# A change to a kernel

A Trainium2 kernel in raw Bass. Each change is traced through the code before it is run; then its result is given, and at the end why.

## The inputs

From the reference program:

~~~python
D_MODEL = 1024
BATCH = 1
SEQ = 512
DEPTH = 1
CHUNK = 64
NORM_EPS = 1e-6
N_HEADS_A = 4
HEAD_DIM_A = 128
KEY_DIM_A = N_HEADS_A * HEAD_DIM_A
VAL_DIM_A = N_HEADS_A * HEAD_DIM_A
CONV_WIDTH = 4
CONV_DIM = 2 * KEY_DIM_A + VAL_DIM_A
N_Q_HEADS_B = 8
N_KV_HEADS_B = 2
GQA_GROUP = N_Q_HEADS_B // N_KV_HEADS_B
HEAD_DIM_B = 64
Q_DIM_B = N_Q_HEADS_B * HEAD_DIM_B
KV_DIM_B = N_KV_HEADS_B * HEAD_DIM_B
WINDOW = 128
WINDOW_CHUNKS = WINDOW // CHUNK
IN_PROJ_WIDTHS = (CONV_DIM, VAL_DIM_A, N_HEADS_A, N_HEADS_A, Q_DIM_B, KV_DIM_B, KV_DIM_B, D_MODEL, D_MODEL)
IN_PROJ_DIM = sum(IN_PROJ_WIDTHS)
N_EXPERT_GROUPS = 4
EXPERTS_PER_GROUP = 4
N_EXPERTS = N_EXPERT_GROUPS * EXPERTS_PER_GROUP
TOP_K_IN_GROUP = 2
D_FF_EXPERT = 256
kernel_name = "hybrid_deltanet_swa_hmoe_block"
_drawn_inputs = setup_inputs
def setup_inputs(seed: int = 0) -> dict:
    key = jax.random.key(seed)
    ks = jax.random.split(key, 20)
    f32 = jnp.float32
    L = DEPTH
    def dense(k, shape, fan_in):
        return jax.random.normal(k, shape, f32) * fan_in ** -0.5
    def gain(k, shape):
        return 1.0 + 0.02 * jax.random.normal(k, shape, f32)
    dt = jnp.exp(jax.random.uniform(ks[5], (L, N_HEADS_A), f32, jnp.log(1e-3), jnp.log(1e-1)))
    return {
        "x": jax.random.normal(ks[0], (BATCH, SEQ, D_MODEL), f32),
        "norm_mix_w": gain(ks[1], (L, D_MODEL)),
        "w_in": dense(ks[2], (L, D_MODEL, IN_PROJ_DIM), D_MODEL),
        "conv_w": dense(ks[3], (L, CONV_WIDTH, CONV_DIM), CONV_WIDTH),
        "a_log": jnp.log(jax.random.uniform(ks[4], (L, N_HEADS_A), f32, 1.0, 16.0)),
        "dt_bias": dt + jnp.log(-jnp.expm1(-dt)),
        "delta_norm_w": gain(ks[6], (L, HEAD_DIM_A)),
        "sinks": 0.5 * jax.random.normal(ks[7], (L, N_Q_HEADS_B), f32),
        "w_out_a": dense(ks[8], (L, VAL_DIM_A, D_MODEL), VAL_DIM_A),
        "w_out_b": dense(ks[9], (L, Q_DIM_B, D_MODEL), Q_DIM_B),
        "w_out": dense(ks[10], (L, D_MODEL, D_MODEL), D_MODEL),
        "norm_ffn_w": gain(ks[11], (L, D_MODEL)),
        "w_router_group": dense(ks[12], (L, D_MODEL, N_EXPERT_GROUPS), D_MODEL),
        "b_router_group": 0.01 * jax.random.normal(ks[13], (L, N_EXPERT_GROUPS), f32),
        "w_router_expert": dense(ks[14], (L, D_MODEL, N_EXPERTS), D_MODEL),
        "b_router_expert": 0.01 * jax.random.normal(ks[15], (L, N_EXPERTS), f32),
        "w_gate": dense(ks[16], (L, N_EXPERTS, D_MODEL, D_FF_EXPERT), D_MODEL),
        "w_up": dense(ks[17], (L, N_EXPERTS, D_MODEL, D_FF_EXPERT), D_MODEL),
        "w_down": dense(ks[18], (L, N_EXPERTS, D_FF_EXPERT, D_MODEL), D_FF_EXPERT),
        "norm_final_w": gain(ks[19], (D_MODEL,)),
    }
def setup_inputs(seed=0):
    import zlib
    import numpy as np
    out = dict(_drawn_inputs(seed))
    spreads = {}
    factors = {'norm_mix_w': 2.678,
     'delta_norm_w': 12.297,
     'sinks': 64.0,
     'b_router_group': 54.081,
     'b_router_expert': 38.696,
     'norm_final_w': 8.067,
     'norm_ffn_w': 8.0}
    for name, (base, spread) in spreads.items():
        noise = np.random.default_rng([zlib.crc32(name.encode()), seed]).standard_normal(out[name].shape)
        drawn = base * np.exp(spread * noise) if base else spread * noise
        out[name] = __import__('jax').numpy.asarray(drawn.astype(out[name].dtype))
    for name, factor in factors.items():
        out[name] = (out[name] * factor).astype(out[name].dtype)
    return out
~~~

## The kernel

This version passes the check below. Parts that the changes do not touch are left out, as marked.

~~~python
from contextlib import ExitStack
import numpy as np
import concourse.bass as bass
from concourse import mybir
F32 = mybir.dt.float32
F32R = mybir.dt.float32r
ALU = mybir.AluOpType
ACT = mybir.ActivationFunctionType
AX = mybir.AxisListType
P = 128
D = 1024
S = 512
KT = D // P
TT = S // P
CHUNK = 64
# ... lines 16 to 19 left out
HB, DB = 8, 64
KVB = 2
GRP = HB // KVB
WIN = 2 * CHUNK
# ... lines 24 to 27 left out
NEG = -1.0e30
C_Z = CONV
C_BA = C_Z + KEYS_A
C_QB = C_BA + 2 * HA
C_KV = C_QB + HB * DB
C_GA = C_KV + 2 * KVB * DB
# ... lines 34 to 45 stand in the diff
WARM = 21
# ... lines 47 to 52 stand in the diff
UNITS = NE + OVER
SEQ = [0, 1, 2, 3]
# ... lines 55 to 64 left out
def build(nc, a, out):
# ... lines 66 to 75 left out
    with ctx:
# ... lines 77 to 89 left out
        fm = at("conv_z_F", [P, 16, S], F32, r_main)
# ... lines 91 to 93 left out
        qb = at("attn_q_F", [P, 4, S], F32, r_b)
        kb = at("attn_k_F", [P, S], F32, r_b + 4 * 4 * S)
        vb = at("attn_v_T", [P, TT, P], F32, r_b + 4 * 5 * S)
# ... lines 97 to 99 left out
        gt = [at(f"gates_F{j}", [P, 4, S], F32, o) for j, o in enumerate((r_x, r_x + 8192, r_g + 16384, r_g))]
        r_o = region(4 * TT * D + 64)
        ob_hi = at("oB_hi", [P, 4, S], F32R, r_o)
        ob_lo = at("oB_lo", [P, 4, S], F32R, r_o + 4 * 4 * S)
# ... lines 104 to 106 left out
        v_f = at("attn_v_F", [P, CHUNK + S], F32, r_o)
# ... lines 108 to 123 left out
        vs = at("attn_v_chunk_back_T", [P, TT, P], F32, r_tmp)
        bias = at("alibi_bias", [P, HB, WIN], F32, r_x)
        pb = [at(f"probs{i}", [P, GRP, WIN], F32, r_x + 4096 + 2048 * i) for i in range(4)]
        pt = at("probs_F", [P, 2, GRP, P], F32, r_x + 12288)
        low = at("chunk_low", [P, TT, HA, P], F32, r_g)
# ... lines 129 to 133 left out
        inv = at("inv", [P, TT, HA, P], F32, r_g + 16384)
        d_s, d_x, d_r, d_vn = (at(n_, [P, HA, P], F32, r_b + o) for n_, o in
# ... lines 136 to 205 left out
        ident = new("ident", [P, P])
# ... lines 207 to 212 left out
        invT = [at(f"inv_T{i}", [P, HA, P], F32, o) for i, o in enumerate((r_tmp + 12288, room))]
        mxs, nmx, esk, sms, den = ([at(f"{n_}{i}", [P, GRP], F32, room + 2048 + 64 * q + 32 * i) for i in range(2)]
# ... lines 215 to 237 left out
        before = new("earlier_tokens", [P, P])
# ... lines 239 to 259 left out
        ps = [ctx.enter_context(nc.psum_tensor(f"bank{i}", [P, S], F32)) for i in range(8)]
# ... lines 261 to 272 left out
        proj_ps, proj_evac = sem("proj_ps"), sem("proj_evac")
        side_ps, side_evac, z_done = sem("side_ps"), sem("side_evac"), sem("z_silu_done")
        conv_done, silu_done = sem("conv_done"), sem("silu_done")
        gd_abs, gd_exp, gd_ln, gates_done = sem("gd_abs"), sem("gd_exp"), sem("gd_ln"), sem("gates_done")
        sc_ps, max_done, exp_done = sem("scores_ps"), sem("max_done"), sem("probs_exp")
        normed, pt_ps, pt_done = sem("probs_normed"), sem("probsF_ps"), sem("probsF_done")
        pv_ps = sem("pv_ps")
        ob_hi_done, ob_lo_done = sem("oB_hi_done"), sem("oB_lo_done")
# ... lines 281 to 287 left out
        turn_ps, turned, lx_ps, lx_done = sem("inv_T_ps"), sem("inv_T_done"), sem("low_inv_ps"), sem("low_inv_done")
# ... lines 289 to 328 left out
        def unit_sources(u):
            r = raw[u % RING][:, :].rearrange("p (k n) -> p k n", k=KT)
# ... lines 331 to 342 stand in the diff
                    o = C_Z + 256 * v
                else:
                    o = (C_GA, C_GB)[v % 2] + 256 * ((v - 2) // 2)
                return [(r, w_in[:, :, o:o + 256])]
            if u < U_OUT:
                cs = slice(256 * (u - U_BRANCH), 256 * (u - U_BRANCH + 1))
                out_b = a["w_out_b"][0].rearrange("(g k d) n -> g d k n", g=KVB, k=GRP)
                return [(r[:, 0:4, :], a["w_out_a"][0].rearrange("(k p) n -> p k n", p=P)[:, :, cs])] + \
                       [(r[DB * g:DB * (g + 1), 4:8, :], out_b[g][:, :, cs]) for g in range(KVB)]
            n_, kh = divmod(u - U_OUT, 2)
# ... lines 353 to 362 left out
        def bc_last(ap, n):
            return ap.unsqueeze(2).broadcast_to([ap.shape[0], ap.shape[1], n])
        def head_of(part, i):
            return i // 2, 2 * part + i % 2
        def head_place(h):
            g, j = divmod(h, GRP)
            return GRP * (j // 2) + 2 * g + j % 2
# ... lines 370 to 376 stand in the diff
        def code_units(b):
            if b < EARLY:
# ... lines 379 to 387 left out
        def out_count(n_, kh, t=TT - 1):
            return (TT + 1) * n_ + (t + 2 if kh else 1)
        def wait_used(eng, v):
            if v < U_SIDE:
                eng.wait_ge(proj_ps, 2 * (v + 1))
            elif v < U_BRANCH:
                eng.wait_ge(side_ps, 2 * (v - U_SIDE + 1))
            elif v < U_OUT:
                eng.wait_ge(mg_ps, 4 * (v - U_BRANCH + 1))
            else:
                eng.wait_ge(out_used, out_count(*divmod(v - U_OUT, 2)))
# ... lines 399 to 419 left out
        def place(kind, u, half=1):
# ... lines 421 to 445 left out
            return sum(PRE_STEPS) + sum(sum(v) for v in STEPS[:m]) + sum(STEPS[m][:n_])
        def turn_back_bank(m):
# ... lines 448 to 453 stand in the diff
        def _(sp):
            for t in range(TT):
                sp.dma_start(x[:, t, :], a["x"][0, t * P:(t + 1) * P, :]).then_inc(x_in[t], 16)
            for u in range(UNITS_PRE):
# ... lines 458 to 460 left out
                for dst, src in unit_sources(u):
                    if u == 0:
                        sp.dma_start(dst[:, :, 0:P], src[:, :, 0:P]).then_inc(first_in, 16)
                        dst, src = dst[:, :, P:], src[:, :, P:]
                    sp.dma_start(dst, src).then_inc(raw_in[u % RING], 16)
                if 4 <= u < 8:
                    for r_ in range(2 * (u - 4), 2 * (u - 4) + 2):
# ... lines 468 to 474 stand in the diff
                        sp.dma_start(low_hbm[TT * HA * b:TT * HA * (b + 1), :].rearrange("c (i j) -> i c j", i=BLOCK),
                                     low[bs, :, :, bs].rearrange("p t h j -> p (t h) j")).then_inc(scratch_out, 16)
                    sp.wait_ge(scratch_out, 16 * (TT + P // BLOCK))
# ... lines 478 to 484 stand in the diff
                            c0 = BLOCK * b + HALF * half
                            p0 = 64 * half + TT * HA * b
                            sp.dma_start(inv_hbm[BLOCK * b:BLOCK * (b + 1), :, c0:c0 + HALF].rearrange("i c n -> c i n"),
                                         sub_x[p0:p0 + TT * HA, :, :]).then_inc(scratch_out, 16)
# ... lines 489 to 495 stand in the diff
                    sp.dma_start(ba_raw[:, :, :], w_in[:, :, C_BA:C_BA + 8]).then_inc(small_in, 16)
                    sp.dma_start(dtb[:, :], a["dt_bias"].to_broadcast([P, HA])).then_inc(small_in, 16)
# ... lines 498 to 548 left out
        def _(pool):
            n = [0]
            def link(ins):
                n[0] += 1
                ins.then_inc(pool_step, 1)
                pool.wait_ge(pool_step, n[0])
# ... lines 555 to 564 left out
            nc.gpsimd.tensor_scalar(negm[:, :], tri[:, :], -1.0, -NEG, ALU.add, ALU.mult).then_inc(pool_set, 1)
            nc.gpsimd.iota(dist_i[:, :], pattern=[[-1, WIN]], base=CHUNK, channel_multiplier=1).then_inc(pool_set, 1)
# ... lines 567 to 659 left out
        def _(act):
            n = [0]
            def link(ins):
                n[0] += 1
                ins.then_inc(act_step, 1)
                act.wait_ge(act_step, n[0])
            def split_hi(u):
                act.wait_ge(raw_in[u % RING], raw_value(u))
                if u >= RING:
                    wait_used(act, u - RING)
                act.activation(whi[u % RING][:, :], raw[u % RING][:, :], ACT.Copy).then_inc(hi_done, 1)
# ... lines 671 to 676 left out
            for t in range(TT):
                act.wait_ge(x_in[t], 16)
                link(act.activation(junk[:, :], x[:, t, :], ACT.Square, accum_out=ssq[:, t:t + 1]))
                act.activation(rst[:, t:t + 1], ssq[:, t:t + 1], ACT.Sqrt, scale=1.0 / D, bias=epsb[:, :]).then_inc(ssq_done, 1)
            act.wait_ge(first_in, 16)
            act.activation(kv_(whi[0])[:, 0:KT // 2, 0:P], kv_(raw[0])[:, 0:KT // 2, 0:P], ACT.Copy).then_inc(first_hi, 1)
            act.activation(kv_(whi[0])[:, KT // 2:, 0:P], kv_(raw[0])[:, KT // 2:, 0:P], ACT.Copy).then_inc(hi_done, 1)
            act.wait_ge(cols_done, 1)
            for k in range(KT):
                act.wait_ge(ht_ps, k + 1)
                act.activation(h_hi[:, k, :], ps[k][:, :], ACT.Copy, scale=cols[:, k:k + 1]).then_inc(ht_hi, 1)
            act.wait_ge(raw_in[0], raw_value(0))
            act.activation(kv_(whi[0])[:, :, P:], kv_(raw[0])[:, :, P:], ACT.Copy).then_inc(hi_done, 1)
            act.wait_ge(small_in, 96)
            act.activation(ba_hi[:, :, :], ba_raw[:, :, :], ACT.Copy).then_inc(ba_hi_done, 1)
            split_hi(1)
            def conv_silu(i):
                act.wait_ge(conv_done, i + 1)
                act.activation(fm[:, CONV_ORDER[i], :], cacc[i % 2][:, :], ACT.Silu).then_inc(silu_done, 1)
# ... lines 696 to 704 left out
            def decay_exps(t):
                act.wait_ge(dec_in, t + 1)
                act.activation(dec_l[t % 2][:, :, :], dec_l[t % 2][:, :, :], ACT.Exp, scale=-1.0).then_inc(dec_done, 1)
                act.activation(kq[:, t, :, :], kq[:, t, :, :], ACT.Exp).then_inc(dec_done, 1)
                act.activation(front[t][:, :, :], bank4(2 + t % 2), ACT.Exp).then_inc(dec_done, 1)
            for i in range(ITEMS):
                act.wait_ge(proj_ps, i + 1)
                if i < CONV_ITEMS:
                    act.wait_ge(fills_set, 3)
# ... lines 714 to 725 stand in the diff
                    conv_silu(i - 1)
                if i == 4:
                    act.wait_ge(ba_copied, 1)
                    act.activation(bta[:, :, :], ba_t[:, :, 0:HA], ACT.Sigmoid).then_inc(gates_done, 1)
                    act.activation(ealog[:, :], alog[:, :], ACT.Exp).then_inc(gd_exp, 1)
                    act.wait_ge(gd_abs, 1)
                    link(act.activation(ga3[:, :, :], ga2[:, :, :], ACT.Exp, scale=-1.0))
                    act.activation(ga2[:, :, :], ga3[:, :, :], ACT.Ln, bias=1.0).then_inc(gd_ln, 1)
                if i == 6:
                    act.wait_ge(gsum_sub, 1)
                    act.activation(gexp[:, :, :, :].rearrange("p a t h -> p a (t h)"), gsum[:, :, :], ACT.Exp).then_inc(gexp_done, 1)
                    square_sums(0)
                if i in (8, 9):
                    decay_exps(2 * i - 16)
# ... lines 740 to 787 stand in the diff
                    if f % 2:
                        split_hi(U_SIDE + f // 2 + 2)
            def inv_turned(n_):
                act.wait_ge(turn_ps, n_ + 1)
# ... lines 792 to 798 stand in the diff
            inv_turned(0)
            low_inv(0)
# ... lines 801 to 803 left out
            for m in range(TT):
# ... lines 805 to 809 left out
                act.activation(d_vn[:, :, :], bank4(6), ACT.Copy).then_inc(vn_done, 1)
                if n_ < TT:
                    low_inv(2 * n_)
# ... lines 813 to 819 stand in the diff
                for h in range(HA):
                    ins = act.activation(d_sq[:, h, :], bank4(7)[:, h, :], ACT.Square, accum_out=osq[:, h:h + 1])
# ... lines 822 to 826 left out
            side_copy(SIDE_ITEMS - 1)
            gated_hi(TT - 1)
            split_hi(U_BRANCH + 1)
            act.wait_ge(side_evac, SIDE_ITEMS)
            for j in range(4):
                act.activation(gt[j][:, :, :], gt[j][:, :, :], ACT.Sigmoid).then_inc(sg_done, 1)
                for r in range(2):
                    act.wait_ge(mul_done, 4 * j + 3 + r)
                    act.activation(m_hi[:, 2 * j + r, :], mrg[:, r, :], ACT.Copy).then_inc(mg_hi, 1)
                split_hi(U_BRANCH + 2 + j)
            for u in range(UNITS_PRE - 2, UNITS_PRE):
                split_hi(u)
            def split_expert(kind, u):
                if kind == KIND_D:
# ... lines 841 to 844 left out
                    dst = [down_home(u)[0][:, h, :] for h in range(2)]
                else:
                    if u >= 2:
                        act.wait_ge(gu_ps, u - 1)
                    dst = halves(gu_hi[u % 2], kind)
                for half in range(2):
                    slot, arrived, _ = place(kind, u, half)
                    act.wait_ge(raw_sem(u, slot), arrived)
                    act.activation(dst[half], eraw[slot][:, :], ACT.Copy).then_inc(ehi_done, 1)
            for t in range(TT):
# ... lines 855 to 862 left out
                act.activation(hf[0][:, :, t * P:(t + 1) * P], bank4(4 + t % 3), ACT.Copy).then_inc(hf_act, 1)
# ... lines 864 to 871 left out
            for t in range(TT):
# ... lines 873 to 877 left out
                act.activation(rst[:, t:t + 1], ssq[:, t:t + 1], ACT.Sqrt, scale=1.0 / D, bias=epsb[:, :]).then_inc(rms_root, 1)
# ... lines 879 to 886 left out
            act.activation(gex[:, :, :], gex[:, :, :], ACT.Exp).then_inc(choice_exp, 1)
            act.wait_ge(choice_step, ED_IN)
            act.activation(dif[:, :], dif[:, :], ACT.Exp).then_inc(choice_exp, 1)
            def split_in_hi(u):
# ... lines 891 to 893 left out
                for h in range(2):
                    act.activation(xs_hi[u % 2][:, 4 * h:4 * h + 4, :], bank4(turn_bank_of(u, h)), ACT.Copy).then_inc(xs_hi_done, 1)
# ... lines 896 to 948 left out
        def _(dve):
            n = [0]
            def link(ins):
                n[0] += 1
                ins.then_inc(dve_step, 1)
                dve.wait_ge(dve_step, n[0])
            def split_lo(u):
                s = u % RING
                dve.wait_ge(hi_done, split_count(u))
                dve.tensor_tensor(wlo[s][:, :], raw[s][:, :], whi[s][:, :].bitcast(F32), ALU.subtract).then_inc(lo_done, 1)
# ... lines 959 to 1036 left out
            def decayed_q(t):
                ts = slice(t * P, (t + 1) * P)
# ... lines 1039 to 1041 left out
                dve.tensor_tensor(fm[:, 0:HA, ts], fm[:, 0:HA, ts], front[t][:, :, :], ALU.mult).then_inc(front_done, 1)
            for i in range(ITEMS):
# ... lines 1044 to 1050 left out
                if i == 6:
# ... lines 1052 to 1054 left out
                    dve.tensor_tensor(gsum[:, 1, :], gsum[:, 2, :], gsum[:, 0, :], ALU.subtract).then_inc(gsum_sub, 1)
                    for t in range(TT):
                        row_source(t)
                if i == 7:
                    dve.wait_ge(gexp_done, 1)
                    for t in range(TT):
                        dve.wait_ge(kqs_done, t + 1)
                        dve.tensor_tensor(kd[:, t, :, :], bank4(turn_bank(t, 0)), bc_last(kds[:, t, :], P), ALU.mult).then_inc(kd_done, 1)
# ... lines 1063 to 1093 left out
                if i == 2:
                    dve.wait_ge(pool_set, DIST_SET)
                    link(dve.tensor_copy(dist[:, :], dist_i[:, :]))
                    link(dve.tensor_scalar(dist[CHUNK:, :], dist[CHUNK:, :], -float(CHUNK), None, ALU.add))
                    link(dve.scalar_tensor_tensor(dist_m[:, :], dist[:, :], -1.0, dist[:, :], ALU.mult, ALU.max))
                    for h in range(HB):
                        slope = 2.0 ** (-8.0 * (h + 1) / HB)
                        dve.tensor_scalar(bias[:, head_place(h), :], dist_m[:, :], -slope, None, ALU.mult)
                if i == 3:
                    dve.wait_ge(ba_copied, 1)
                    for t in range(TT):
# ... lines 1105 to 1160 stand in the diff
                dve.wait_ge(v_ps, n_ + 1)
                dve.tensor_tensor(d_v[n_ % 2][:, :, :], bank4(5), bc_last(bv[:, n_, :], P), ALU.mult).then_inc(v_done, 1)
            def level(n_, wide):
                dve.wait_ge(turned, n_ + 1)
                dve.wait_ge(e_ps, 2 * n_ + wide + 1)
                b = 64 if wide else BLOCK
                for q in range(0, P, 2 * b):
                    lo_, up = slice(q, q + b), slice(q + b, q + 2 * b)
                    if not wide:
                        dve.tensor_scalar(inv[up, n_, :, lo_], bank4(4)[up, :, lo_], -1.0, None, ALU.mult)
                    ins = dve.tensor_scalar(invT[n_ % 2][lo_, :, up], bank4(3)[lo_, :, up], -1.0, None, ALU.mult)
                ins.then_inc(level_done, 1)
            def gated_lo(m):
                dve.wait_ge(oa_hi_done, m + 1)
                ts = slice(m * P, (m + 1) * P)
                dve.tensor_tensor(oa_lo[:, :, ts], d_of[:, :, :], oa_hi[:, :, ts].bitcast(F32), ALU.subtract).then_inc(oa_lo_done, 1)
# ... lines 1177 to 1186 left out
            for m in range(TT):
# ... lines 1188 to 1215 left out
                dve.tensor_tensor(d_on[:, :, :], bank4(7), bc_last(ors[:, :], P), ALU.mult).then_inc(on_done, 1)
# ... lines 1217 to 1222 left out
            for j in range(4):
                for r in range(4):
# ... lines 1225 to 1228 left out
                    if r < 2:
                        dve.tensor_tensor(prod[:, h, :], gt[j][:, g_, :], branch_bank(j, r)[:, :], ALU.mult).then_inc(mul_done, 1)
# ... lines 1231 to 1242 left out
            def split_expert_lo(kind, u, halves_=(0, 1)):
                for half in halves_:
                    slot, _, count = place(kind, u, half)
                    dve.wait_ge(ehi_done, count)
                    if kind == KIND_D:
                        dst, hi = down_home(u)[1][:, half, :], down_home(u)[0][:, half, :]
                    else:
                        dst, hi = halves(gu_lo[u % 2], kind)[half], halves(gu_hi[u % 2], kind)[half]
# ... lines 1251 to 1488 left out
        def _(pe):
# ... lines 1490 to 1539 left out
            def k_products(t, q):
                ts = slice(t * P, (t + 1) * P)
# ... lines 1542 to 1545 left out
            for i in range(ITEMS):
# ... lines 1547 to 1557 left out
                if i >= 2:
                    pe.wait_ge(proj_evac, i - 1)
                bank = ps[i % 2]
# ... lines 1561 to 1619 left out
            at_step = [0]
            def side(steps):
                for _ in range(steps):
                    f, k = divmod(at_step[0], KT)
                    at_step[0] += 1
                    u = U_SIDE + f // 2
                    hi, lo = kv_(whi[u % RING]), kv_(wlo[u % RING])
                    cs = slice(P * (f % 2), P * (f % 2 + 1))
                    if k == 0:
                        pe.wait_ge(lo_done, split_count(u))
                        if f >= 2:
                            pe.wait_ge(side_evac, f - 1)
                    ins = three(side_bank(f)[:, :], hi[:, k, cs], lo[:, k, cs], h_hi[:, k, :], h_lo[:, k, :],
# ... lines 1633 to 1687 stand in the diff
                ins.then_inc(turn_ps, 1)
            def v_turn(n_):
# ... lines 1690 to 1721 stand in the diff
            for m in range(TT):
                ts = slice(m * P, (m + 1) * P)
                n_ = m + 1
                more = n_ < TT
                if m:
                    pe.wait_ge(s_done, m)
                    for h in range(HA):
                        ins = pe.matmul(bank4(6)[:, h, :], fm[:, HA + h, ts], d_s[:, h, :], start=True, stop=True)
                    ins.then_inc(ks_ps, 1)
                side(STEPS[m][0])
# ... lines 1732 to 1736 left out
                side(STEPS[m][1])
                pe.wait_ge(level_done, 2 * m + 2)
# ... lines 1739 to 1745 stand in the diff
                ins.then_inc(vn_ps, 1)
                if m:
                    pe.wait_ge(on_done, m)
                    for h in range(HA):
# ... lines 1750 to 1756 stand in the diff
                    pe.wait_ge(v_done, n_ + 1)
                    for h in range(HA):
# ... lines 1759 to 1765 left out
                        pe.wait_ge(oaf_done, m)
                    inv_add(n_, 0)
# ... lines 1768 to 1774 stand in the diff
                side(STEPS[m][5])
                pe.wait_ge(on_done, m + 1)
                for h in range(HA):
                    ins = pe.transpose(bank4(turn_back_bank(m))[:, h, :], d_on[:, h, :], ident[:, :])
                ins.then_inc(oat_ps, 1)
            assert at_step[0] == SIDE_ITEMS * KT
            for j in range(4):
                u = U_BRANCH + j
                hi, lo = kv_(whi[u % RING]), kv_(wlo[u % RING])
                pe.wait_ge(lo_done, split_count(u))
                for r in range(4):
                    cs = slice(P * (r % 2), P * (r % 2 + 1))
                    xh, xl = (ob_hi, ob_lo) if r < 2 else (oa_hi, oa_lo)
                    if j == 0 and r == 2:
                        pe.wait_ge(oa_lo_done, TT)
                    if j == 1:
                        pe.wait_ge(side_evac, SIDE_ITEMS)
# ... lines 1792 to 1798 left out
            def residual_turn(half, t):
# ... lines 1800 to 1805 left out
                for k in range(4):
                    c0 = P * (4 * half + k)
# ... lines 1808 to 1821 left out
            for n_ in range(2):
                for kh in range(2):
# ... lines 1824 to 1829 left out
                    for t in range(TT):
                        ts = slice(t * P, (t + 1) * P)
# ... lines 1832 to 1866 left out
            def row_codes(b):
                pe.wait_ge(hot_done, b + 1)
                u0, n_u = code_units(b)
                for u in range(u0, u0 + n_u):
                    c0 = (u - u0) * (TT if b < EARLY else 2 * TT)
# ... lines 1872 to 1977 left out
~~~

## The check

Each version is built for the chip and then run in the instruction-level simulator with its race detector on. The run must end, and the outputs must be finite and agree with the reference within bounds. A version can fail by a data race, a semaphore race, a deadlock, NaN or inf, wrong values, a read of memory that it has not written, or a refusal by the build. The simulator fills memory that was never written with NaN and refuses most reads of bytes that still belong to an earlier tile. The race detector takes semaphore waits and drains, with what follows from them, as order. Queue order serves between TensorE's matmuls and transposes, except in the row-tile case below; on another engine it does not order a compute instruction's write after an earlier compute instruction's read, whatever the distance. It also counts as data races, when nothing orders them, two engines on one PSUM bank and 32-partition quadrant, reads included; two matmuls from different row tiles of one tiling mode into one bank and quadrant; and two Pool instructions in which different Q7 cores both read or both write the same 16 partitions, the cores being counted from each operand's start partition. A wait on an engine's compute instruction covers its earlier compute instructions. Most reads of SBUF or PSUM bytes last written under another tensor's name are refused, padding included.

## Change 1, to the kernel above

~~~diff
--- before.py
+++ after.py
@@ -34,12 +34,15 @@
 C_GB = C_GA + D
 U = 2048
 RING = 2
-U_SIDE = 9
-U_BRANCH = U_SIDE + 2 + 8
+U_SIDE = 8
+U_Z = U_SIDE + 1
+U_BRANCH = U_Z + 2 + 8
 U_OUT = U_BRANCH + 4
 UNITS_PRE = U_OUT + 4
 ITEMS = 2 * U_SIDE
+Q_SIDE = 2
 Z_ITEMS = KEYS_A // P
+EARLY_SIDE = Q_SIDE + Z_ITEMS
 SIDE_ITEMS = 2 * (U_BRANCH - U_SIDE)
 CONV_ITEMS = CONV // P
 CONV_ORDER = [4, 5, 6, 7, 0, 1, 2, 3, 8, 9, 10, 11]
@@ -47,6 +50,9 @@
 BLOCK = 32
 HALF = BLOCK // 2
 PRE_STEPS = (4, 4, 4, 4, 4)
+ATTN_STEPS = ((3, 6), (2, 3), (3, 3), (2, 3), (2, 3), (2, 3), (2, 3), (2, 2), (2, 2))
+SIDE_COPIED = (1, 3, 4, 6)
+SIDE_SPLIT = (2, 6)
 STEPS = ((4, 4, 6, 4, 4, 4), (4, 4, 6, 4, 4, 4), (4, 4, 6, 4, 4, 4), (4, 2, 4, 6, 6, 8))
 KIND_G, KIND_U, KIND_D = 0, 1, 2
 OVER = 2 * S // P - 1
@@ -331,12 +337,12 @@
             if u < 6:
                 c0 = P * CONV_ORDER[2 * u]
                 return [(r, w_in[:, :, c0:c0 + 256])]
-            if u < 8:
+            if 6 < u <= U_SIDE:
                 q = w_in[:, :, C_QB:C_QB + HB * DB].rearrange("p k (g j c) -> p k j g c", g=KVB, j=GRP)
-                return [(r[:, :, 128 * i + 64 * g:128 * i + 64 * g + 64], q[:, :, 2 * (u - 6) + i, g, :])
+                return [(r[:, :, 128 * i + 64 * g:128 * i + 64 * g + 64], q[:, :, 2 * (u - 7) + i, g, :])
                         for i in range(2) for g in range(KVB)]
             if u < U_BRANCH:
-                v = u - U_SIDE
+                v = u - U_Z
                 if v < 0:
                     o = C_KV
                 elif v < 2:
@@ -370,7 +376,7 @@
         def bank4(i):
             return ps[i][:, :].rearrange("p (h c) -> p h c", h=4)
         def side_bank(f):
-            return ps[f % 2 + (6 if f < Z_ITEMS else 0)]
+            return ps[f % 2 + (6 if f < EARLY_SIDE else 0)]
         def branch_bank(j, r):
             return ps[4 * ((j + 1) % 2) + r]
         EARLY = 5
@@ -448,6 +454,11 @@
             return 4 if m < TT - 1 else 2
         def kq_bank(t):
             return (6, 7, 4, 5)[t]
+        def value_bank(v):
+            return ps[4 + v % 2][:, 0:2 * P].rearrange("p (j q) -> p j q", j=2)
+        def out_b_at(tile, v):
+            part, m = divmod(v, TT)
+            return tile[:, 2 * part:2 * part + 2, m * P:(m + 1) * P]
         def turn_bank(t, q):
             return (4, 5, 2, 3)[t] if q else (2, 3, 6, 7)[t]
         @block.sync
@@ -468,7 +479,7 @@
                         for half in range(2):
                             sp.dma_start(o_rows[P * r_:P * (r_ + 1), S * half:S * (half + 1)],
                                          sub_t[:, :, :].rearrange("p i c -> p (i c)")).then_inc(slots_out, 16)
-                if u == U_SIDE - 1:
+                if u == U_SIDE:
                     sp.wait_ge(low_done, TT)
                     for b in range(P // BLOCK):
                         bs = slice(BLOCK * b, BLOCK * (b + 1))
@@ -478,7 +489,7 @@
                     for half in range(2):
                         sp.dma_start(sub_l[64 * half:64 * half + 64, :, :].rearrange("p i j -> p (i j)"),
                                      low_hbm[:, :]).then_inc(low_in, 16)
-                if u == U_SIDE + 3:
+                if u == U_Z + 3:
                     sp.wait_ge(pool_set, SUB_DONE)
                     for half in range(2):
                         for b in range(P // BLOCK):
@@ -489,7 +500,7 @@
                     sp.wait_ge(scratch_out, 16 * (TT + 3 * (P // BLOCK)))
                     sp.wait_ge(front_done, TT)
                     sp.dma_start(inv[:, :, :, :].rearrange("p t h c -> p (t h) c"), inv_hbm[:, :, :]).then_inc(inv_in, 16)
-                if u == U_SIDE + 4:
+                if u == U_Z + 4:
                     sp.dma_start(rw_raw[:, :, 0:NG], a["w_router_group"][0].rearrange("(k p) n -> p k n", k=KT)).then_inc(x2_in, 16)
                     sp.dma_start(rw_raw[:, :, NG:], a["w_router_expert"][0].rearrange("(k p) n -> p k n", k=KT)).then_inc(x2_in, 16)
                 if u == 1:
@@ -714,12 +725,12 @@
                     if i >= 2:
                         act.wait_ge(conv_done, i - 1)
                     act.activation(xpad[i % 2][:, 3:3 + S], ps[i % 2][:, :], ACT.Copy).then_inc(proj_evac, 1)
-                elif i < 16:
-                    act.activation(qb[:, i - 12, :], ps[i % 2][:, :], ACT.Copy).then_inc(proj_evac, 1)
-                elif i == 16:
+                elif i == 12:
                     act.activation(kb[:, :], ps[i % 2][:, :], ACT.Copy).then_inc(proj_evac, 1)
+                elif i == 13:
+                    act.activation(v_f[:, CHUNK:], ps[i % 2][:, :], ACT.Copy).then_inc(proj_evac, 1)
                 else:
-                    act.activation(v_f[:, CHUNK:], ps[i % 2][:, :], ACT.Copy).then_inc(proj_evac, 1)
+                    act.activation(qb[:, i - 14, :], ps[i % 2][:, :], ACT.Copy).then_inc(proj_evac, 1)
                 if i % 2 == 1 and i < ITEMS - 1:
                     split_hi((i - 1) // 2 + 2)
                 if 1 <= i <= CONV_ITEMS:
@@ -740,48 +751,50 @@
                     decay_exps(2 * i - 15)
                 if i == 11:
                     square_sums(1)
+            split_hi(U_Z)
             act.wait_ge(vt_ps, 1)
             act.activation(vb[:, :, :], bank4(4), ACT.Copy).then_inc(vb_done, 1)
             act.activation(vs[:, :, :], bank4(5), ACT.Copy).then_inc(vb_done, 1)
             def side_copy(f):
                 act.wait_ge(side_ps, f + 1)
-                if f < Z_ITEMS:
-                    dst = fm[:, CONV_ITEMS + f, :]
+                if f < Q_SIDE:
+                    dst = qb[:, 2 + f, :]
+                elif f < EARLY_SIDE:
+                    dst = fm[:, CONV_ITEMS + f - Q_SIDE, :]
                 else:
-                    dst = gt[(f - Z_ITEMS) // 4][:, (f - Z_ITEMS) % 4, :]
+                    dst = gt[(f - EARLY_SIDE) // 4][:, (f - EARLY_SIDE) % 4, :]
                 act.activation(dst, side_bank(f)[:, :], ACT.Copy).then_inc(side_evac, 1)
-            def probs_exp(a_):
-                v, b = a_ % 4, a_ % 2
-                act.wait_ge(max_done, a_ + 1)
+            def probs_exp(v):
+                b = v % 2
+                act.wait_ge(max_done, v + 1)
                 for h in range(GRP):
-                    act.activation(pb[v][:, h, :], pb[v][:, h, :], ACT.Exp, bias=nmx[b][:, h:h + 1],
+                    act.activation(pb[v % 4][:, h, :], pb[v % 4][:, h, :], ACT.Exp, bias=nmx[b][:, h:h + 1],
                                    accum_out=sms[b][:, h:h + 1])
                 act.activation(esk[b][:, :], esk[b][:, :], ACT.Exp).then_inc(exp_done, 1)
-            def probs_turned(a_):
-                act.wait_ge(pt_ps, a_ + 1)
-                if a_ >= 2:
-                    act.wait_ge(pv_ps, a_ // 2)
-                act.activation(pt[:, a_ % 2, :, :], bank4(2 + a_ % 2), ACT.Copy).then_inc(pt_done, 1)
+            def probs_turned(v):
+                act.wait_ge(pt_ps, v + 1)
+                if v >= 2:
+                    act.wait_ge(pv_ps, v - 1)
+                act.activation(pt[:, v % 2, :, :], bank4(2 + v % 2), ACT.Copy).then_inc(pt_done, 1)
+            def out_hi(v):
+                act.wait_ge(pv_ps, v + 1)
+                act.activation(out_b_at(ob_hi, v), value_bank(v), ACT.Copy).then_inc(ob_hi_done, 1)
             probs_exp(0)
-            probs_exp(1)
-            split_hi(U_SIDE + 1)
-            for m in range(TT):
-                for part in range(2):
-                    a_ = 2 * m + part
-                    probs_turned(a_)
-                    if a_ + 2 < 2 * TT:
-                        probs_exp(a_ + 2)
-                    if a_ in (0, 2, 4):
-                        side_copy(a_ // 2)
-                    if a_ == 4:
-                        split_hi(U_SIDE + 2)
-                act.wait_ge(pv_ps, m + 1)
-                act.activation(ob_hi[:, :, m * P:(m + 1) * P], bank4(4 + m % 2), ACT.Copy).then_inc(ob_hi_done, 1)
-            side_copy(Z_ITEMS - 1)
-            split_hi(U_SIDE + 3)
-            copied = [Z_ITEMS]
+            side_copy(0)
+            for v in range(2 * TT):
+                probs_turned(v)
+                if v + 1 < 2 * TT:
+                    probs_exp(v + 1)
+                out_hi(v)
+                if v in SIDE_COPIED:
+                    side_copy(1 + SIDE_COPIED.index(v))
+                if v in SIDE_SPLIT:
+                    split_hi(U_Z + 1 + SIDE_SPLIT.index(v))
+            side_copy(EARLY_SIDE - 1)
+            split_hi(U_Z + 3)
+            copied = [EARLY_SIDE]
             def side_copies(steps):
-                while KT * (copied[0] + 1 - Z_ITEMS) <= steps:
+                while KT * (copied[0] + 1 - EARLY_SIDE) <= steps:
                     f = copied[0]
                     copied[0] += 1
                     side_copy(f)
@@ -792,7 +805,11 @@
                 act.activation(invT[n_ % 2][:, :, :], bank4(2), ACT.Copy).then_inc(turned, 1)
             def low_inv(c):
                 act.wait_ge(lx_ps, c + 1)
-                act.activation(d_x[:, :, :], bank4(2), ACT.Copy).then_inc(lx_done, 1)
+                if c % 2:
+                    act.activation(d_x[0:64, :, 64:], bank4(2)[0:64, :, 64:], ACT.Copy).then_inc(lx_done, 1)
+                else:
+                    act.activation(d_x[0:64, :, 0:64], bank4(2)[0:64, :, 0:64], ACT.Copy)
+                    act.activation(d_x[64:, :, 64:], bank4(2)[64:, :, 64:], ACT.Copy).then_inc(lx_done, 1)
             def gated_hi(m):
                 act.wait_ge(oaf_done, m + 1)
                 act.activation(oa_hi[:, :, m * P:(m + 1) * P], d_of[:, :, :], ACT.Copy).then_inc(oa_hi_done, 1)
@@ -813,7 +830,7 @@
                 if m:
                     gated_hi(m - 1)
                 else:
-                    act.wait_ge(side_evac, Z_ITEMS)
+                    act.wait_ge(side_evac, EARLY_SIDE)
                     act.activation(fm[:, CONV_ITEMS:, :], fm[:, CONV_ITEMS:, :], ACT.Silu).then_inc(z_done, 1)
                 side_copies(steps_at(m, 3))
                 act.wait_ge(o_ps, m + 1)
@@ -1105,56 +1122,57 @@
                         ins = dve.tensor_tensor(ga1[:, t, :], ba_t[:, t, HA:], dtb[:, :], ALU.add)
                     link(ins)
                     dve.scalar_tensor_tensor(ga2[:, :, :], ga1[:, :, :], -1.0, ga1[:, :, :], ALU.mult, ALU.max).then_inc(gd_abs, 1)
-            for v in range(2):
-                ins = dve.memset(pb[v][0:CHUNK, :, 0:CHUNK], NEG)
-            link(ins)
-            def score_max(a_):
-                m, part, v, b = a_ // 2, a_ % 2, a_ % 4, a_ % 2
+            link(dve.memset(pb[0][0:CHUNK, :, 0:CHUNK], NEG))
+            def score_max(v):
+                part, m = divmod(v, TT)
+                p_, b = pb[v % 4], v % 2
                 sink = sinkb[:, :].rearrange("p (g a j) -> p a g j", g=KVB, a=2)[:, part, :, :]
                 by_group = lambda tile: tile[:, :].rearrange("p (g j) -> p g j", g=KVB)
-                dve.wait_ge(sc_ps, m + 1)
-                if a_ >= 2:
-                    dve.wait_ge(normed, a_ - 1)
-                if a_ >= 4:
-                    dve.wait_ge(pt_ps, a_ - 3)
+                if v >= 4:
+                    dve.wait_ge(pt_ps, v - 3)
+                if v == TT:
+                    link(dve.memset(p_[0:CHUNK, :, 0:CHUNK], NEG))
+                dve.wait_ge(sc_ps, v + 1)
+                if v >= 2:
+                    dve.wait_ge(normed, v - 1)
                 for g in range(KVB):
-                    bank = bank4(g)[:, 2 * part:2 * part + 2, :]
+                    bank = bank4(g)[:, 0:2, :]
                     hs = GRP * part + 2 * g
                     for rows_, c0 in (((slice(0, CHUNK), CHUNK), (slice(CHUNK, P), 0)) if not m else ((slice(0, P), 0),)):
-                        ins = dve.scalar_tensor_tensor(pb[v][rows_, 2 * g:2 * g + 2, c0:], bank[rows_, :, c0:], DB ** -0.5,
+                        ins = dve.scalar_tensor_tensor(p_[rows_, 2 * g:2 * g + 2, c0:], bank[rows_, :, c0:], DB ** -0.5,
                                                        bias[rows_, hs:hs + 2, c0:], ALU.mult, ALU.add)
                 link(ins)
-                link(dve.tensor_reduce(mxs[b][:, :], pb[v][:, :, :], AX.X, ALU.max))
+                link(dve.tensor_reduce(mxs[b][:, :], p_[:, :, :], AX.X, ALU.max))
                 link(dve.tensor_tensor(by_group(mxs[b]), by_group(mxs[b]), sink, ALU.max))
                 dve.tensor_scalar(nmx[b][:, :], mxs[b][:, :], -1.0, None, ALU.mult)
                 dve.tensor_tensor(by_group(esk[b]), sink, by_group(mxs[b]), ALU.subtract).then_inc(max_done, 1)
-            def probs_norm(a_):
-                v, b = a_ % 4, a_ % 2
-                dve.wait_ge(exp_done, a_ + 1)
+            def probs_norm(v):
+                p_, b = pb[v % 4], v % 2
+                dve.wait_ge(exp_done, v + 1)
                 link(dve.tensor_tensor(den[b][:, :], sms[b][:, :], esk[b][:, :], ALU.add))
                 link(dve.reciprocal(den[b][:, :], den[b][:, :]))
-                dve.tensor_tensor(pb[v][:, :, :], pb[v][:, :, :], bc_last(den[b][:, :], WIN), ALU.mult).then_inc(normed, 1)
-            def out_lo(m):
-                dve.wait_ge(ob_hi_done, m + 1)
-                ts = slice(m * P, (m + 1) * P)
-                dve.tensor_tensor(ob_lo[:, :, ts], bank4(4 + m % 2), ob_hi[:, :, ts].bitcast(F32), ALU.subtract).then_inc(ob_lo_done, 1)
+                dve.tensor_tensor(p_[:, :, :], p_[:, :, :], bc_last(den[b][:, :], WIN), ALU.mult).then_inc(normed, 1)
+            def out_lo(v):
+                dve.wait_ge(ob_hi_done, v + 1)
+                dve.tensor_tensor(out_b_at(ob_lo, v), value_bank(v), out_b_at(ob_hi, v).bitcast(F32),
+                                  ALU.subtract).then_inc(ob_lo_done, 1)
             score_max(0)
             score_max(1)
-            for a_ in range(2 * TT):
-                probs_norm(a_)
-                if a_ == 0:
-                    split_lo(U_SIDE + 1)
-                if a_ == 6:
-                    split_lo(U_SIDE + 2)
-                if a_ >= 2 and a_ % 2 == 0:
-                    out_lo(a_ // 2 - 1)
-                if a_ + 2 < 2 * TT:
-                    score_max(a_ + 2)
-            out_lo(TT - 1)
-            split_lo(U_SIDE + 3)
-            split = [Z_ITEMS]
+            probs_norm(0)
+            for v in range(2 * TT):
+                if v + 2 < 2 * TT:
+                    score_max(v + 2)
+                if v + 1 < 2 * TT:
+                    probs_norm(v + 1)
+                out_lo(v)
+                if v == 0:
+                    split_lo(U_Z)
+                if v in SIDE_SPLIT:
+                    split_lo(U_Z + 1 + SIDE_SPLIT.index(v))
+            split_lo(U_Z + 3)
+            split = [EARLY_SIDE]
             def side_splits(steps):
-                while KT * (split[0] + 2 - Z_ITEMS) <= steps:
+                while KT * (split[0] + 2 - EARLY_SIDE) <= steps:
                     split_lo(U_SIDE + split[0] // 2 + 2)
                     split[0] += 2
             def v_beta(n_):
@@ -1633,55 +1651,62 @@
                                 k == 0, k == KT - 1)
                     if k == KT - 1:
                         ins.then_inc(side_ps, 1)
-            pe.wait_ge(proj_evac, ITEMS)
+            pe.wait_ge(proj_evac, 14)
             pe.wait_ge(front_done, TT)
             for t in range(TT):
                 pe.transpose(bank4(4)[:, t, :], v_f[:, CHUNK + t * P:CHUNK + (t + 1) * P], ident[:, :])
             for t in range(TT):
                 ins = pe.transpose(bank4(5)[:, t, :], v_f[:, t * P:(t + 1) * P], ident[:, :])
             ins.then_inc(vt_ps, 1)
-            def scores(m):
-                if m:
-                    pe.wait_ge(max_done, 2 * m)
-                for j in range(GRP):
+            def scores(v):
+                part, m = divmod(v, TT)
+                if v:
+                    pe.wait_ge(max_done, v)
+                else:
+                    pe.wait_ge(proj_evac, ITEMS)
+                if part:
+                    pe.wait_ge(side_evac, Q_SIDE)
+                for j in range(2):
                     for g in range(KVB):
                         d = slice(DB * g, DB * (g + 1))
                         for half in range(2):
                             q0 = m * P + CHUNK * half
                             k0 = max(0, q0 - CHUNK)
                             ins = pe.matmul(bank4(g)[CHUNK * half:CHUNK * (half + 1), j, k0 - (q0 - CHUNK):],
-                                            qb[d, j, q0:q0 + CHUNK], kb[d, k0:q0 + CHUNK], start=True, stop=True)
+                                            qb[d, 2 * part + j, q0:q0 + CHUNK], kb[d, k0:q0 + CHUNK], start=True, stop=True)
                 ins.then_inc(sc_ps, 1)
-            def probs_turn(a_):
-                pe.wait_ge(normed, a_ + 1)
-                if a_ >= 2:
-                    pe.wait_ge(pt_done, a_ - 1)
+            def probs_turn(v):
+                pe.wait_ge(normed, v + 1)
+                if v >= 2:
+                    pe.wait_ge(pt_done, v - 1)
                 for h in range(GRP):
-                    ins = pe.transpose(bank4(2 + a_ % 2)[:, h, :], pb[a_ % 4][:, h, :], ident[:, :])
+                    ins = pe.transpose(bank4(2 + v % 2)[:, h, :], pb[v % 4][:, h, :], ident[:, :])
                 ins.then_inc(pt_ps, 1)
-            def weigh_values(m):
-                pe.wait_ge(pt_done, 2 * m + 2)
+            def weigh_values(v):
+                m = v % TT
+                pe.wait_ge(pt_done, v + 1)
                 pe.wait_ge(vb_done, 2)
-                if m >= 2:
-                    pe.wait_ge(ob_lo_done, m - 1)
+                if v >= 2:
+                    pe.wait_ge(ob_lo_done, v - 1)
                 for half in range(2):
                     qs_ = slice(CHUNK * half, CHUNK * (half + 1))
                     for g in range(KVB):
                         d = slice(DB * g, DB * (g + 1))
-                        o = ps[4 + m % 2][d, :].rearrange("p (a j q) -> p a j q", a=2, j=2)[:, :, :, qs_]
-                        ins = pe.matmul(o, (vb if half else vs)[:, m, d], pt[:, :, 2 * g:2 * g + 2, qs_], start=True, stop=True)
+                        ins = pe.matmul(value_bank(v)[d, :, qs_], (vb if half else vs)[:, m, d], pt[:, v % 2, 2 * g:2 * g + 2, qs_],
+                                        start=True, stop=True)
                 ins.then_inc(pv_ps, 1)
             scores(0)
-            side(8)
-            for m in range(TT):
-                if m + 1 < TT:
-                    scores(m + 1)
-                probs_turn(2 * m)
-                side(3)
-                probs_turn(2 * m + 1)
-                side(2)
-                weigh_values(m)
-                side(1)
+            side(ATTN_STEPS[0][0])
+            scores(1)
+            side(ATTN_STEPS[0][1])
+            for v in range(2 * TT):
+                if v + 2 < 2 * TT:
+                    scores(v + 2)
+                probs_turn(v)
+                side(ATTN_STEPS[1 + v][0])
+                weigh_values(v)
+                side(ATTN_STEPS[1 + v][1])
+            assert at_step[0] == EARLY_SIDE * KT
             def inv_turn(n_):
                 for h in range(HA):
                     ins = pe.transpose(bank4(2)[:, h, :], inv[:, n_, h, :], ident[:, :])
@@ -1690,32 +1715,41 @@
                 for h in range(HA):
                     ins = pe.transpose(bank4(5)[:, h, :], fm[:, 2 * HA + h, n_ * P:(n_ + 1) * P], ident[:, :])
                 ins.then_inc(v_ps, 1)
-            def low_inverse(n_):
+            def half_tile(q):
+                return slice(P // 2 * q, P // 2 * (q + 1))
+            def low_inverse(n_, wide):
                 for h in range(HA):
-                    ins = pe.matmul(bank4(2)[:, h, :], low[:, n_, h, :], invT[n_ % 2][:, h, :], start=True, stop=True)
+                    for q in range(1 if wide else 2):
+                        rows_ = half_tile(1 if wide else q)
+                        ins = pe.matmul(bank4(2)[half_tile(q), h, rows_], low[rows_, n_, h, half_tile(q)],
+                                        invT[n_ % 2][rows_, h, rows_], start=True, stop=True)
                 ins.then_inc(lx_ps, 1)
             def inv_add(n_, wide):
                 pe.wait_ge(lx_done, 2 * n_ + wide + 1)
                 if not wide:
                     for h in range(HA):
-                        pe.matmul(bank4(4)[:, h, :], d_x[:, h, :], inv[:, n_, h, :], start=True, stop=True)
+                        for q in range(2):
+                            d = half_tile(q)
+                            pe.matmul(bank4(4)[d, h, d], d_x[d, h, d], inv[d, n_, h, d], start=True, stop=True)
                 for h in range(HA):
-                    ins = pe.matmul(bank4(3)[:, h, :], inv[:, n_, h, :], d_x[:, h, :], start=True, stop=True)
+                    for q in range(1 if wide else 2):
+                        d, cs = half_tile(q), half_tile(1 if wide else q)
+                        ins = pe.matmul(bank4(3)[d, h, cs], inv[d, n_, h, d], d_x[d, h, cs], start=True, stop=True)
                 ins.then_inc(e_ps, 1)
             pe.wait_ge(inv_in, 16)
             pe.wait_ge(pt_done, 2 * TT)
             inv_turn(0)
             side(PRE_STEPS[0] // 2)
-            pe.wait_ge(ob_lo_done, TT)
+            pe.wait_ge(ob_lo_done, 2 * TT)
             v_turn(0)
             side(PRE_STEPS[0] - PRE_STEPS[0] // 2)
             pe.wait_ge(turned, 1)
-            low_inverse(0)
+            low_inverse(0, 0)
             side(PRE_STEPS[1])
             inv_add(0, 0)
             side(PRE_STEPS[2])
             pe.wait_ge(level_done, 1)
-            low_inverse(0)
+            low_inverse(0, 1)
             side(PRE_STEPS[3])
             inv_add(0, 1)
             side(PRE_STEPS[4])
@@ -1739,7 +1773,7 @@
                 if m:
                     pe.wait_ge(r_done, m)
                 else:
-                    pe.wait_ge(side_evac, Z_ITEMS)
+                    pe.wait_ge(side_evac, EARLY_SIDE)
                 src = d_r if m else d_v[0]
                 for h in range(HA):
                     ins = pe.matmul(bank4(6)[:, h, :], invT[m % 2][:, h, :], src[:, h, :], start=True, stop=True)
@@ -1750,7 +1784,7 @@
                         pe.matmul(bank4(7)[:, h, :], fm[:, h, ts], d_s[:, h, :], start=h == 0, stop=False)
                 if more:
                     pe.wait_ge(turned, n_ + 1)
-                    low_inverse(n_)
+                    low_inverse(n_, 0)
                 side(STEPS[m][2])
                 pe.wait_ge(vn_done, m + 1)
                 if more:
@@ -1768,7 +1802,7 @@
                 side(STEPS[m][3])
                 if more:
                     pe.wait_ge(level_done, 2 * n_ + 1)
-                    low_inverse(n_)
+                    low_inverse(n_, 1)
                 side(STEPS[m][4])
                 if more:
                     inv_add(n_, 1)
~~~

### Trace

1. The diff, hunk by hunk.
 - Constants: `U_SIDE` 9→8, `U_Z`=9, `U_BRANCH`=9+2+8=19 (was 19), `ITEMS` 18→16, `Q_SIDE`=2, `EARLY_SIDE`=6, `SIDE_ITEMS`=22.
 - New step tables for the attention stage.
 - `unit_sources`: unit 6 becomes K/V, units 7 and 8 become Q.
 - `side_bank`: banks 6/7 for f<6. New `value_bank` and `out_b_at`.
 - SP: the scratch blocks are keyed by `U_SIDE` and `U_Z`.
 - ACT: item 12→`kb`, 13→`v_f`, 14/15→`qb[0..1]`, side items 0/1→`qb[2..3]`; attention goes one step v=4*part+m at a time; `low_inv` copies halves of bank 2 into `d_x`.
 - DVE: score, norm and out_lo per v; one memset at the start and one at v=4.
 - PE: scores, turn and weigh per v in banks 0/1, 2/3 and 4/5; `low_inverse` and `inv_add` on 64-row tiles in banks 2, 3 and 4.

2. Units. u=6 fails `6 < u`, so v=-3 and o=`C_KV`: 128 K columns, then 128 V columns, matching items 12 and 13. u=7 gives j=0,1 and u=8 gives j=2,3, matching `qb` 0,1 and `2 + f`. Units 9,10 have v=0,1 (z); 11..18 are gates. SP block positions stay at absolute u=8, 12 and 13. Units with four DMAs move from 6,7 to 7,8. `raw_value` is left out, so whether it counts from `unit_sources` is not visible.

3. Step budget. `ATTN_STEPS` sums 9+5+6+5+5+5+5+4+4=48=6·8, so the assert holds. The rest is 20+3·26+30=128=16·8; 48+128=176=22·8.

4. ACT splits. i=1..13 odd give units 2..8, then `split_hi(U_Z)` is 9, v=2 gives 10, v=6 gives 11, afterwards 12. `side_copies` at f=7 gives 8+3+2=13, and f=19 gives 19; unit 20 is explicit. `wait_used` for unit 9 asks for proj_ps 16, for unit 10 side_ps 2, for 11 side_ps 4, for 12 side_ps 6. DVE printed splits: 9 at v=0, 10 at v=2, 11 at v=6, 12 after, then 8+3+2=13. The item-loop part of DVE is left out; it must supply unit 8.

5. Does attention deadlock? PE: scores(0), steps 0-2, scores(1) on max_done 1, steps 3-8. f=0 completes at step 7, so ACT `side_copy(0)` proceeds. DVE finishes score_max(1) and norm(0). PE v=0: scores(2) on max_done 2, turn(0), steps to 11, weigh(0), steps to 14. ACT: turned(0), exp(1), out_hi(0). DVE: score_max(2), norm(1), out_lo(0), split_lo(9). PE v=1: step 16 starts f=2, needing lo of unit 9 and side_evac 1; both are available. ACT v=1 copies f=1, complete at step 15.
 PE v=2: scores(4) waits side_evac 2, given by ACT v=1. Step 24 (f=3) also needs 2. At v=4, step 32 (f=4) needs unit 10 (split at v=2) and side_evac 3 (copied at v=3). ACT v=4 copies f=3, complete at step 31, before weigh(4). At v=6, step 40 needs side_evac 4; the f=4 copy at v=6 needs step 39, done in v=5. v=7 ends at step 48, and then `side_copy(5)`. No cycle.

6. Buffers in attention. scores(v) overwrites banks 0/1 after max_done v. turn(v) reuses bank 2+v%2 after pt_done v-1. weigh(v) reuses bank 4+v%2 after ob_lo_done v-1, and that value follows the ACT read through ob_hi_done. For v=0,1, vb_done 2 closes the old contents. `pt` slot v%2 is rewritten after pv_ps v-1, which is weigh(v-2). `pb[v%4]` is rewritten after pt_ps v-3, which is turn(v-4). `esk`, `nmx` and `sms` of parity b are rewritten after normed v-1, i.e. norm(v-2).

7. Mask. For m=0 only columns 64 on are written for rows 0:64. v=4 reuses `pb[0]`, whose corner holds old probabilities; the memset under `v == TT` follows pt_ps 1 and is linked before the reduce. v=1..3 and 5..7 write all 128 columns. The unwritten PSUM corner is not read. Head indices `GRP * part + 2 * g` match `head_place`.

8. Row tiles in attention. The scores for group g contract rows 64g and write only bank g, so each bank sees one row tile. weigh contracts all 128 rows.

9. Order of `kb` and `v_f` writes. They now come at items 12 and 13 rather than 16 and 17. What else lives at `r_b+8192` and at `r_o` is in left-out lines. `v_f` is read after proj_evac 14, which is item 13's increment. `ob_hi` overlays it, and ACT waits vt_ps first. `qb[0]` was already written at item 12. scores(0) waits proj_evac 16 for `qb[0..1]` and for the bank 0/1 reads.

10. Bank switch. Step 48 writes bank 0 (f=6); probs_turn(7) waited normed 8, which follows max_done 8, so DVE has finished reading. `gt[0]` over `bias` and `pb`: side_ps 7 comes at step 55, after the PE wait on ob_lo_done 8. Banks 6/7 pass to the delta stage after side_evac 6. z goes to `fm` 12..15 with f-Q_SIDE=0..3, before the Silu wait on 6.

11. Half-tile inverse: is any dropped term non-zero? Narrow: `level` uses 32-blocks inside each 64 half; `invT` is block diagonal at 32 then, so rows of the same half suffice. Wide: wanted is [0:64, 64:128]. bank 2 there is the sum over r of low[r,k]·invT[r,j] with j≥64; after the narrow level `invT` is block diagonal at 64, so r in 64:128, which is `rows_ = half_tile(1)`. bank 3 is the sum over k of inv[k,i]·d_x[k,j] with i<64; `inv` has no wide update, so k in 0:64. Both match.

12. Are all bytes read written? Even `low_inv` fills both diagonal quarters of `d_x`; narrow `inv_add` reads just those. Odd fills [0:64, 64:]; wide reads just that. `level` narrow reads stay in diagonal quarters of banks 3 and 4; wide reads [0:64, 64:128]. No stale name or unwritten PSUM is touched. The increment on the second ACT copy covers the first.

13. Row-tile conflicts. The Trainium skill (PSUM) makes two row tiles of one tiling mode in one bank and quadrant, when nothing orders them, a collision. Narrow: q=0 uses rows 0:64 and partitions 0:64, q=1 rows and partitions 64:128, so quadrants are disjoint. Bank 2 wide uses rows 64:128 into partitions 0:64, where narrow used rows 0:64. Between them: lx_ps, lx_done, the wait in `inv_add`, then level_done, so they are ordered. The next tile's narrow write follows lx_done of the wide one and a `turned` wait. Bank 3 wide uses rows 0:64 in the low quadrants, the same tile as narrow. Each matmul is start and stop with nothing open in those banks, so cleared bits harm nothing. lhsT and rhs start at the same partition, 0 or 64, and the outputs start at 0 or 64: legal.

14. Weighing. Counts, banks, arithmetic and row tiles close. The riskiest new access is the wide `low_inverse` into bank 2 from row tile 64, closed by `pe.wait_ge(lx_done, 2 * n_ + wide + 1)` in the preceding narrow `inv_add`. What remains is in left-out lines: `raw_value`, the DVE item loop, and earlier tenants beneath `kb` and `v_f`. The printed lines show no fault, so the forecast is a pass.

Verdict before the run: it passes the check (chance of passing: 80 in 100).

### Result

The version passed the check. It also gave the right result on a Trainium2 chip.

## Why change 1 passed

A near version deadlocked:

~~~text
DeadlockException: Deadlock detected!
simulate(): machine quiescent with 16 timeline(s) still parked — deadlock:
  Core 0: DVE waits for ACT, ACT waits for PE, PE waits for DVE.
  Core 0: DVE is stuck at I-3
~~~

From that version to this one:

~~~diff
--- before.py
+++ after.py
@@ -792,4 +792,5 @@
                     split_hi(U_Z + 1 + SIDE_SPLIT.index(v))
             side_copy(EARLY_SIDE - 1)
+            split_hi(U_Z + 3)
             copied = [EARLY_SIDE]
             def side_copies(steps):
@@ -1169,4 +1170,5 @@
                 if v in SIDE_SPLIT:
                     split_lo(U_Z + 1 + SIDE_SPLIT.index(v))
+            split_lo(U_Z + 3)
             split = [EARLY_SIDE]
             def side_splits(steps):
~~~

The change splits side-weight units by hand during attention and by formula afterwards, so the seam between the two is where it could most easily break. The hand splits give unit 9 (`split_hi(U_Z)`, `split_lo(U_Z)`) and units 10 and 11 (through `SIDE_SPLIT`). After `copied = [EARLY_SIDE]` and `split = [EARLY_SIDE]`, the first formula split is 8 + 3 + 2 = 13. Unit 12 is therefore supplied only by `split_hi(U_Z + 3)` on ACT and `split_lo(U_Z + 3)` on DVE.

The consumer is PE's `side`. Item f=8 uses unit 8 + 4 = 12 and starts at step index 64. Attention covers 48 steps and `PRE_STEPS` another 20, so PE reaches `pe.wait_ge(lo_done, split_count(u))` for unit 12 before the m loop.

The near version lacks exactly those two lines. Its message names a ring: DVE waits for ACT, ACT for PE, PE for DVE. The likely pairs are DVE at `hi_done` for a later unit, ACT at `turn_ps`, and PE at `lo_done` for unit 12; the message names no semaphore and I-3 cannot be matched to a printed line.

The deciding rule comes from the code: each unit PE consumes needs one hi and one lo split before its wait. Here the hi split precedes too: unit 12 needs `side_ps` 6, which attention's 48 steps deliver.

The trace in hindsight. Step 4 decided it, by enumerating ACT units 2 to 13 and DVE's printed units 9 to 13, with unit 12 supplied "afterwards". It did not tie unit 12 to its consumer, PE's item f=8 at step index 64, though step 5 traced the earlier items the same way. 

Steps 2, 4 and 9 leaned on left-out lines: `raw_value`, DVE's split of unit 8, and the earlier tenants beneath `kb` and `v_f`. The simulator pass shows that none of these breaks the checked run. The correct chip result is separate evidence for the values. The half-tile algebra and row-tile ordering of steps 11 to 13 are consistent with both runs.

To carry over. When a change moves the boundary between hand-placed ring splits and a formula that continues them, list every unit on both splitting engines across the seam, and match each to the consumer's wait and the step at which it is reached.
